# A change to a kernel

A Trainium2 kernel in raw Bass. Each change is traced through the code before it is run; then its result is given, and at the end why.

## The inputs

From the reference program:

~~~python
D_MODEL = 1024
BATCH = 1
SEQ = 512
DEPTH = 2
HEAD_DIM = 64
N_HEADS_A = D_MODEL // (2 * HEAD_DIM)
N_KV_GROUPS = 2
HEADS_PER_GROUP = N_HEADS_A // N_KV_GROUPS
A_WIDTH = N_HEADS_A * HEAD_DIM
KV_WIDTH = N_KV_GROUPS * HEAD_DIM
ROPE_DIM = HEAD_DIM // 4
ROPE_THETA = 500000.0
CMP_BLOCK = 32
CMP_STRIDE = 16
CMP_HIDDEN = 2 * HEAD_DIM
SEL_BLOCK = 64
SEL_TOPK = 16
WINDOW = 512
Q_CHUNK = 128
N_BRANCH = 3
CONV_WIDTH = 3
B_WIDTH = D_MODEL - A_WIDTH
P_IN = A_WIDTH + 6 * KV_WIDTH + N_BRANCH * N_HEADS_A + 3 * B_WIDTH
POOL_WINDOWS = (2, 4, 8, 16)
POOL_GROUP = D_MODEL // len(POOL_WINDOWS)
D_FF = 2816
N_EVEN = (DEPTH + 1) // 2
N_ODD = DEPTH // 2
EPS = 1e-6
NEG = -1e30
kernel_name = 'hybrid_nsa_shortconv_pool_macaron'
_drawn_inputs = setup_inputs
def setup_inputs(seed: int = 0) -> dict:
    key = jax.random.key(seed)
    ks = jax.random.split(key, 20)
    f32 = jnp.float32
    def nrm(k, shape, fan_in):
        return jax.random.normal(k, shape, f32) * (fan_in ** -0.5)
    def gain(k, shape):
        return 1.0 + 0.02 * jax.random.normal(k, shape, f32)
    x = jax.random.normal(ks[0], (BATCH, SEQ, D_MODEL), f32)
    positions = jnp.broadcast_to(jnp.arange(SEQ, dtype=jnp.int32), (BATCH, SEQ))
    return {
        'x': x,
        'positions': positions,
        'ffn_norm': gain(ks[1], (DEPTH, 2, D_MODEL)),
        'ffn_w_gate': nrm(ks[2], (DEPTH, 2, D_MODEL, D_FF), D_MODEL),
        'ffn_w_up': nrm(ks[3], (DEPTH, 2, D_MODEL, D_FF), D_MODEL),
        'ffn_w_down': nrm(ks[4], (DEPTH, 2, D_FF, D_MODEL), D_FF),
        'mix_norm': gain(ks[5], (DEPTH, D_MODEL)),
        'hyb_w_in': nrm(ks[6], (N_EVEN, D_MODEL, P_IN), D_MODEL),
        'hyb_q_norm': gain(ks[7], (N_EVEN, HEAD_DIM)),
        'hyb_k_norm': gain(ks[8], (N_EVEN, N_BRANCH, HEAD_DIM)),
        'hyb_cmp_pos': 0.02 * jax.random.normal(ks[9], (N_EVEN, 2, CMP_BLOCK, HEAD_DIM), f32),
        'hyb_cmp_w1': nrm(ks[10], (N_EVEN, 2, CMP_BLOCK * HEAD_DIM, CMP_HIDDEN), CMP_BLOCK * HEAD_DIM),
        'hyb_cmp_w2': nrm(ks[11], (N_EVEN, 2, CMP_HIDDEN, HEAD_DIM), CMP_HIDDEN),
        'hyb_conv_w': nrm(ks[12], (N_EVEN, CONV_WIDTH, B_WIDTH), CONV_WIDTH),
        'hyb_w_out': nrm(ks[13], (N_EVEN, A_WIDTH + B_WIDTH, D_MODEL), A_WIDTH + B_WIDTH),
        'pool_w': nrm(ks[14], (N_ODD, len(POOL_WINDOWS), POOL_GROUP, POOL_GROUP), POOL_GROUP),
        'pool_scale': 0.5 + 0.05 * jax.random.normal(ks[15], (N_ODD, D_MODEL), f32),
    }
def setup_inputs(seed=0):
    import zlib
    import numpy as np
    out = dict(_drawn_inputs(seed))
    spreads = {}
    factors = {'ffn_norm': 3.444,
     'hyb_q_norm': 8.0,
     'hyb_k_norm': 8.0,
     'hyb_cmp_pos': 8.0,
     'pool_scale': 8.0}
    for name, (base, spread) in spreads.items():
        noise = np.random.default_rng([zlib.crc32(name.encode()), seed]).standard_normal(out[name].shape)
        drawn = base * np.exp(spread * noise) if base else spread * noise
        out[name] = jnp.asarray(drawn.astype(out[name].dtype))
    for name, factor in factors.items():
        out[name] = (out[name] * factor).astype(out[name].dtype)
    return out
~~~

## The kernel

This version passes the check below. Parts that the changes do not touch are left out, as marked.

~~~python
from contextlib import ExitStack
import numpy as np
import concourse.bass as bass
from concourse import mybir
F32 = mybir.dt.float32
F32R = mybir.dt.float32r
BF16 = mybir.dt.bfloat16
I32 = mybir.dt.int32
ALU = mybir.AluOpType
ACT = mybir.ActivationFunctionType
AX_X = mybir.AxisListType.X
P = 128
T = 512
D = 1024
KD = D // P
# ... lines 16 to 18 left out
DH = 64
HEADS = 8
NQ = 4
NC = 31
NCP = 32
EPS = 1e-6
NEG = -1e30
TE = T + 16
# ... lines 27 to 43 left out
for ffn in range(4):
# ... lines 45 to 48 left out
    DMAS[U_LOOP + 4 * u] = 2
for u in range(KD):
    DMAS[U_OUT + u] = 3
def landed_by(n):
    return 16 * sum(DMAS[m] for m in range(n % 4, n + 1, 4))
# ... lines 54 to 59 stand in the diff
AUX = ["gains", "rows", "pos", "rot_ks", "rot_kw", "t_vs", "t_vw", "t_gates", "rot_q0", "rot_q1", "rot_q2", "w2", "rot_kc",
       "t_vc", "rot_q3"]
LAST_P = 24
OUT_AFTER = ((0, 1), (2, 3), (4, 5), (6, 7))
OUT_PARTS = ((0, 2), (2, 4), (4, 6), (6, 7), (7, 8))
R_FFN, R_MIX, R_PSC, R_CONV, R_QN, R_KN, R_POS, N_ROWS = 0, 32, 48, 56, 68, 69, 72, 104
C_ID, C_ONE, C_BLK, C_ROT, C_MASK = 0, 128, 256, 384, 512
C_CMASK = 640
C_FREQ = 768
C_VALID = 769
C_POOL = 770
N_CONST = C_POOL + 64
# ... lines 72 to 108 left out
def build(nc, A, out):
    with ExitStack() as ctx:
        def sb(name, shape, dt=F32, where=ctx):
            return where.enter_context(nc.sbuf_tensor(name, shape, dt))
        def sem(name):
            return ctx.enter_context(nc.semaphore(name))
        consts = sb("consts", [P, N_CONST])
        ident_b = sb("ident_b", [P, P], BF16)
        ones_r = sb("ones_r", [P, P], F32R)
        mask_b = sb("mask_b", [P, P + NQ * NCP], BF16)
        cols = sb("cols", [P, N_ROWS])
        x_t = sb("x_t", [P, KD * T])
        with ExitStack() as before_output:
            xg_hi = sb("xg_hi", [P, KD * T], F32R, before_output)
        out_rows = sb("out_rows", [P, NQ, D])
        xg_lo = sb("xg_lo", [P, KD * T], F32R)
        raw = sb("raw", [P, 4, KH2 * P])
        w_hi = sb("w_hi", [P, 2, KH2 * P], F32R)
        w_lo = sb("w_lo", [P, 2, KH2 * P], F32R)
        with ExitStack() as at_sums:
            ss_parts = sb("ss_parts", [P, 2, T], F32R, at_sums)
        work = sb("work", [P, 2, T])
        scratch = sb("scratch", [P, 4, T])
        work2, sq, ss, ms = (scratch[:, i, :] for i in range(4))
        rstd = sb("rstd", [P, T])
        cos_t = sb("cos_t", [P, TE])
# ... lines 135 to 145 stand in the diff
            act_hi = sb("act_hi", [P, KF * T], F32R, ffn_ctx)
            act_lo = sb("act_lo", [P, KF * T], F32R, ffn_ctx)
        with ExitStack() as mix_ctx:
            def mb(name, shape, dt=F32):
                return sb(name, shape, dt, mix_ctx)
            qf = mb("qf", [P, NQ * T])
# ... lines 152 to 177 left out
        with ExitStack() as pool_ctx:
            h_pad = sb("h_pad", [P, KD, TE], F32, pool_ctx)
            sums_v = [sb(f"sums_v{i}", [P, 2, TE], F32, pool_ctx) for i in range(2)]
            sums_p = [sb(f"sums_p{i}", [P, 2, TE], F32, pool_ctx) for i in range(2)]
        ps_s = ctx.enter_context(nc.psum_tensor("ps_s", [P, 4, T], F32))
        ps_y = ctx.enter_context(nc.psum_tensor("ps_y", [P, 2, T], F32))
        ps_stat = ctx.enter_context(nc.psum_tensor("ps_stat", [P, T], F32))
        ps_aux = ctx.enter_context(nc.psum_tensor("ps_aux", [P, T], F32))
        raw_landed = [sem(f"raw_landed{i}") for i in range(4)]
        const_landed = sem("const_landed")
# ... lines 188 to 194 stand in the diff
        rows_turned = sem("rows_turned")
        x_turned = sem("x_turned")
        consts_cast = sem("consts_cast")
        x_ready = sem("x_ready")
        xg_hi_ready = sem("xg_hi_ready")
        xg_lo_ready = sem("xg_lo_ready")
        sq_ready = sem("sq_ready")
        ss_step = sem("ss_step")
        ss_hi_ready = sem("ss_hi_ready")
        ss_lo_ready = sem("ss_lo_ready")
        stat_done = sem("stat_done")
        ms_ready = sem("ms_ready")
        root_ready = sem("root_ready")
# ... lines 208 to 210 left out
        a_ready = sem("a_ready")
        act_hi_ready = sem("act_hi_ready")
        act_lo_ready = sem("act_lo_ready")
        aux_done = sem("aux_done")
        aux_free = sem("aux_free")
        pos_ready = sem("pos_ready")
        pool_step = sem("pool_step")
        pos_landed = sem("pos_landed")
# ... lines 219 to 280 left out
        out_stored = sem("out_stored")
        ident = consts[:, C_ID:C_ID + P]
        ones = consts[:, C_ONE:C_ONE + P]
        block_ones = consts[:, C_BLK:C_BLK + P]
        rot = consts[:, C_ROT:C_ROT + P]
# ... lines 286 to 291 stand in the diff
            return STATS.index(name) - STATS.index("ks") + 1
        def turned_parts(slot_):
            if slot_:
                return pt_b[:, 0, :], pt_b[:, 1, :]
            return xg_hi[:, 4 * T:8 * T], xg_lo[:, 4 * T:8 * T]
# ... lines 297 to 300 left out
        def f32(ap):
            return ap.bitcast(F32)
# ... lines 303 to 305 left out
        def window_sum(tt, then, g, buffers):
# ... lines 307 to 312 left out
            then(tt(src[:, :, 16:32], src[:, :, 16:32],
                    consts[:, C_POOL + 16 * g:C_POOL + 16 * g + 16].unsqueeze(1).to_broadcast([P, 2, 16]), ALU.mult))
            return src
        def x_less_z(tt, g):
            x = x_t[:, 2 * g * T:(2 * g + 2) * T].rearrange("p (k t) -> p k t", k=2)
            return tt(x, x, h_pad[:, 2 * g:2 * g + 2, 16:TE], ALU.subtract)
# ... lines 319 to 326 stand in the diff
                    sp.dma_start(dst, src).then_inc(raw_landed[n % 4], 16)
            def slot(n, blocks=KD):
# ... lines 329 to 336 stand in the diff
            def load_down(ffn, i):
                for u in range(4):
# ... lines 339 to 346 stand in the diff
                    load_down(ffn, i)
            load_ffn(0)
            w_in = A["hyb_w_in"][0]
            for u, col in enumerate((COL_KS, COL_KW, COL_KC, COL_VC, COL_VS, COL_VW, COL_G)):
                load(U_MIX + u, 0, (slot(U_MIX + u), blocks_of(w_in[:, col:col + P])))
            for u in range(4):
                w1 = A["hyb_cmp_w1"][0, u // 2][(u % 2) * KD * P:(u % 2 + 1) * KD * P, :]
# ... lines 354 to 375 left out
            for first, end in OUT_PARTS:
                sp.wait_ge(out_copied, end)
                sp.dma_start(out[0, :, first * P:end * P].rearrange("(q p) f -> p q f", p=P),
                             out_rows[:, :, first * P:end * P]).then_inc(out_stored, 16)
            sp.wait_ge(out_stored, 16 * len(OUT_PARTS))
        @block.tensor
        def _(pe):
            mm = nc.tensor.matmul
            def three(bank, hi, lo, x_hi, x_lo, first, last, **kw):
                mm(bank, hi, x_hi, start=first, stop=False, **kw)
                mm(bank, hi, x_lo, start=False, stop=False, **kw)
                return mm(bank, lo, x_hi, start=False, stop=last, **kw)
            def stat(index, weights, source, cols_=T):
# ... lines 389 to 398 stand in the diff
                for place, k in enumerate(order):
                    if midway and place == midway[0]:
                        midway[1]()
                    if version is not None:
                        pe.wait_ge(xg_lo_ready, KD * XG_OF[version] + place + 1)
                    last_mm = three(bank, w_hi[:, n % 2, k * P:(k + 1) * P], w_lo[:, n % 2, k * P:(k + 1) * P],
                                    tile_of(x_hi, k0 + k), tile_of(x_lo, k0 + k),
                                    first and place == 0, last and place == BLOCKS[n] - 1)
                last_mm.then_inc(unit_done, 1)
            def up(ffn, version, i, peeled):
                for u in range(4):
# ... lines 410 to 422 stand in the diff
                    if h == 0:
                        pe.wait_ge(x_ready, KD * version_out + d - 1)
                    pe.wait_ge(act_lo_ready, KF * ffn + (h + 1) * KH2)
                    unit(n, i, ps_y[:, u // 2, :], act_hi, act_lo, k0=h * KH2, first=(h == 0), last=(h == 1))
# ... lines 427 to 429 left out
            def leave(d):
                pe.wait_ge(x_ready, KD * 6 + d + 1)
                at_least(pe, out_copied, d - 3)
                for q in range(NQ):
                    t = nc.tensor.transpose(ps_s[:, d % 4, q * P:(q + 1) * P], x_t[:, d * T + q * P:d * T + (q + 1) * P],
                                            ident)
                t.then_inc(out_turned, 1)
            def run_ffn(ffn, version, version_out):
                up(ffn, version, 0, True)
                with pe.Fori(1, KF // 2) as i:
                    up(ffn, version, i, False)
                with pe.Fori(0, KD // 2 - (ffn == 3)) as i:
# ... lines 442 to 467 stand in the diff
                unit(n, i, ps_y[:, 0, :] if p == LAST_P else ps_s[:, p % 4, :], xg_hi, xg_lo, **kw)
            def aux_start(name, i=0):
                pe.wait_ge(aux_free, AUX.index(name) + i)
            def head_stat(name, tile, i=0):
                pe.wait_ge(head_sq, head_tiles(name) + i)
                pe.wait_ge(ms_ready, STATS.index(name) + i)
                mm(ps_stat[:, :], block_ones, tile, start=True, stop=True).then_inc(stat_done, 1)
            def rotate(name, slot_, i=0):
                aux_start("rot_" + name, i)
                pe.wait_ge(gained, head_tiles(name) + i)
                mm(ps_aux[:, :], rot, work[:, slot_, :], start=True, stop=True).then_inc(aux_done, 1)
            def turn_vt(name, count, rows_):
# ... lines 480 to 484 left out
                t.then_inc(aux_done, 1)
            def compress(c):
# ... lines 487 to 489 left out
                for h in range(2):
                    n = U_W1 + 2 * c + h
                    pe.wait_ge(lo_ready, n + 1)
                    for k in range(KD):
                        at = (h * KD + k) * 2 * NCP
                        b_hi, b_lo = (pt_b[:, c, part + at:part + at + 2 * NCP].unsqueeze(1).to_broadcast([P, 4, 2 * NCP])
                                      for part in (0, 2 * T))
                        last_mm = three(ps_s[:, p % 4, 0:8 * NCP],
# ... lines 498 to 516 left out
            def project_four(b, i, extra=None):
                for u in range(4):
                    project(U_LOOP + 4 * b + u, i, 9 + 4 * b + u,
                            midway=(5, lambda: head_stat("q3" if b else "q0", sq[:, :], i)) if u == 1 else
# ... lines 521 to 533 left out
            for c in range(2):
                pe.wait_ge(hid_lo_ready, c + 1)
                last_mm = three(ps_aux[:, c * 2 * NCP:(c + 1) * 2 * NCP], w2_hi[:, c, :], w2_lo[:, c, :],
# ... lines 537 to 552 left out
            def scores(j, s):
# ... lines 554 to 560 left out
                for br in range(2):
# ... lines 562 to 564 left out
                    last_mm = mm(bank[:, 0:wide], query, k_lo[:, br, g, 0:wide], start=False, stop=True)
# ... lines 566 to 643 left out
            def from_attention(d):
                n = U_OUT + d
                for k in range(4):
                    last_mm = three(ps_s[:, 2 + d % 2, :], w_hi[:, n % 2, k * P:(k + 1) * P],
# ... lines 648 to 661 left out
            banks = [ps_s[:, 0, :], ps_s[:, 1, :], ps_s[:, 2, :], ps_s[:, 3, :], ps_y[:, 0, :], ps_y[:, 1, :],
                     ps_aux[:, :], ps_stat[:, :]]
            for u, g in enumerate(POOL_ORDER):
# ... lines 665 to 671 left out
                for o in range(2):
                    for k in range(2):
                        at = (2 * k + o) * P
                        last_mm = three(banks[2 * u + o], w_hi[:, n % 2, at:at + P], w_lo[:, n % 2, at:at + P],
# ... lines 676 to 681 left out
        def _(act):
            def copy(dst, src):
                return nc.scalar.copy(dst, src)
            def split(n, i=0):
                at_least(act, unit_done, n - 1 + 4 * i)
                act.wait_ge(raw_landed[n % 4], landed_by(n) + 16 * DMAS[n] * i)
                copy(w_hi[:, n % 2, 0:BLOCKS[n] * P], raw[:, n % 4, 0:BLOCKS[n] * P]).then_inc(hi_ready, 1)
            def xg_high(d, gain):
                nc.scalar.activation(tile_of(xg_hi, d), tile_of(x_t, d), ACT.Copy,
                                     scale=cols[:, bass.ds(gain + d, 1)]).then_inc(xg_hi_ready, 1)
            def take_x(version, d, gain, odd=None):
                at_least(act, ss_step, KD * version + d - 1)
                act.wait_ge(x_ready, KD * version + d + 1)
                if gain is not None:
                    xg_high(d, gain)
                nc.scalar.activation(square_of(d % 2 if odd is None else odd), tile_of(x_t, d),
                                     ACT.Square).then_inc(sq_ready, 1)
            def sums_high(version):
                act.wait_ge(ss_step, KD * (version + 1))
                copy(ss_parts[:, 0, :], ss[:, :]).then_inc(ss_hi_ready, 1)
            def root(name, width, cols_=T, i=0):
                index = STATS.index(name) + i
                act.wait_ge(stat_done, index + 1)
                at_least(act, root_ready, index)
                nc.scalar.activation(ms[:, 0:cols_], ps_stat[:, 0:cols_], ACT.Sqrt, scale=1.0 / width,
                                     bias=eps_col[:, :]).then_inc(ms_ready, 1)
            def up(ffn, b, i, first=False):
                for u in range(4):
# ... lines 710 to 715 left out
                    if u % 2 == 0:
                        act.wait_ge(gate_scaled, KF * ffn + f + 1)
                        nc.scalar.activation(work[:, u // 2, :], work[:, u // 2, :], ACT.Silu).then_inc(silu_ready, 1)
                    else:
                        act.wait_ge(a_ready, KF * ffn + f + 1)
                        copy(tile_of(act_hi, f), work[:, u // 2, :]).then_inc(act_hi_ready, 1)
            def down(ffn, version_out, gain, b, i, last=False):
                for u in range(4):
                    d = 2 * (b + i) + u // 2
                    n = U_FFN[ffn] + 2 * KF + 4 * b + u + 2
                    if n < U_END:
# ... lines 727 to 736 stand in the diff
                    up(ffn, 0, i)
                up(ffn, KF // 2 - 1, 0)
                if ffn == 0:
                    rope_tables()
                with act.Fori(0, KD // 2 - 1) as i:
# ... lines 742 to 774 stand in the diff
                nc.scalar.activation(dst, src, ACT.Square).then_inc(head_sq, 1)
            def split_keys(br):
                act.wait_ge(rope_ready, head_tiles("ks") + br)
                for g in range(2):
                    for h in range(2):
                        last = copy(k_hi[h * DH:(h + 1) * DH, br, g, :], work[g * DH:(g + 1) * DH, br, :])
                last.then_inc(k_hi_ready, 1)
            def odd_keys(c):
# ... lines 783 to 785 left out
                copy(e[DH:P, :, 0:T - 1], e[0:DH, :, 1:T]).then_inc(odd_ready, 1)
            def split_values(br):
                act.wait_ge(aux_done, AUX.index("t_vs") + br + 1)
                copy(v_hi[:, br, :], ps_aux[:, :]).then_inc(v_hi_ready, 1)
            def split_blocks(c):
                act.wait_ge(blk_step, 4 * (c + 1))
                copy(pt_b[:, c, 0:2 * T], qf[:, c * 2 * T:(c + 1) * 2 * T]).then_inc(blk_hi_ready, 1)
            def tanh(c):
                act.wait_ge(gelu_in, c + 1)
                nc.scalar.activation(hid[:, 1, c, :], hid[:, 1, c, :], ACT.Tanh, scale=0.7978845608028654).then_inc(gelu_tanh, 1)
            def split_hidden(c):
                act.wait_ge(hid_ready, c + 1)
                copy(hid_hi[:, c, :], hid[:, 0, c, :]).then_inc(hid_hi_ready, 1)
            def kc_square():
                square_in = kcv[:, 0, :]
                act.wait_ge(aux_free, AUX.index("w2") + 1)
# ... lines 802 to 945 left out
            banks = [ps_s[:, 0, :], ps_s[:, 1, :], ps_s[:, 2, :], ps_s[:, 3, :], ps_y[:, 0, :], ps_y[:, 1, :],
                     ps_aux[:, :], ps_stat[:, :]]
            def take_product(u):
                act.wait_ge(unit_done, U_POOL + u + 1)
                for o in range(2):
                    d = 2 * POOL_ORDER[u] + o
                    last = nc.scalar.activation(h_pad[:, d, 16:TE], banks[2 * u + o], ACT.Copy,
                                                scale=cols[:, R_PSC + d:R_PSC + d + 1])
# ... lines 954 to 983 left out
        def _(dve):
            tt = nc.vector.tensor_tensor
            stt = nc.vector.scalar_tensor_tensor
            ts = nc.vector.tensor_scalar
# ... lines 988 to 991 left out
                dve.wait_ge(dve_step, steps[0])
            def split(n, i=0):
                dve.wait_ge(hi_ready, n + 1 + 4 * i)
                size = BLOCKS[n] * P
# ... lines 996 to 1002 stand in the diff
                    at_least(dve, gained, head_tiles(name) - 1 + i)
                dve.wait_ge(ms_ready, STATS.index(name) + i + 1)
                nc.vector.reciprocal(dst, ms[:, 0:cols_]).then_inc(root_ready, 1)
            def xg_low(version, d, gain):
                place = tile_order(2).index(d) if version == 2 else d
                dve.wait_ge(xg_hi_ready, KD * XG_OF[version] + place + 1)
                stt(tile_of(xg_lo, d), tile_of(x_t, d), cols[:, bass.ds(gain + d, 1)], f32(tile_of(xg_hi, d)),
                    ALU.mult, ALU.subtract).then_inc(xg_lo_ready, 1)
            def up(ffn, version, b, i, first=False):
                for u in range(4):
                    n, f = U_FFN[ffn] + 4 * b + u, 2 * (b + i) + u // 2
# ... lines 1014 to 1021 stand in the diff
                        tt(work[:, u // 2, :], ps_s[:, u // 2, :], rstd[:, :], ALU.mult).then_inc(gate_scaled, 1)
                    else:
                        a = work[:, u // 2, :]
                        tt(work2[:, :], ps_s[:, 2 + u // 2, :], rstd[:, :], ALU.mult).then_inc(up_scaled, 1)
                        dve.wait_ge(silu_ready, KF * ffn + f + 1)
                        dve.wait_ge(up_scaled, KF * ffn + f + 1)
                        tt(a, a, work2[:, :], ALU.mult).then_inc(a_ready, 1)
                        dve.wait_ge(act_hi_ready, KF * ffn + f + 1)
                        tt(tile_of(act_lo, f), a, f32(tile_of(act_hi, f)), ALU.subtract).then_inc(act_lo_ready, 1)
            def leave(d):
                dve.wait_ge(out_turned, d + 1)
                nc.vector.tensor_copy(out_rows[:, :, d * P:(d + 1) * P],
                                      ps_s[:, d % 4, :].rearrange("p (q f) -> p q f", q=NQ)).then_inc(out_copied, 1)
            def down(ffn, version_out, gain, b, i):
                for u in range(4):
# ... lines 1037 to 1039 left out
                    if u % 2:
                        dve.wait_ge(unit_done, n + 1 + 4 * i)
                        stt(tile_of(x_t, d), ps_y[:, u // 2, :], 0.5, tile_of(x_t, d), ALU.mult,
                            ALU.add).then_inc(x_ready, 1)
                        if gain is not None:
                            xg_low(version_out, d, gain)
# ... lines 1046 to 1056 stand in the diff
                with dve.Fori(0, KD // 2 - 1) as i:
                    down(ffn, version_out, gain, 0, i)
                down(ffn, version_out, gain, KD // 2 - 1, 0)
            nc.vector.memset(eps_col[:, :], EPS)
# ... lines 1061 to 1082 stand in the diff
                bank = ps_y[:, 0, :] if p == LAST_P else ps_s[:, p % 4, :]
                tt(dst, bank[src_rows, :], rstd[src_rows, :], ALU.mult).then_inc(proj_scaled, 1)
            def gain_and_norm(name, gain, dst, cols_=T, i=0):
                dve.wait_ge(root_ready, STATS.index(name) + 1 + i)
                stt(dst, dst, cols[:, gain:gain + 1], ss[:, 0:cols_], ALU.mult, ALU.mult).then_inc(gained, 1)
            def rope(name, dst, i=0):
                dve.wait_ge(aux_done, AUX.index("rot_" + name) + 1 + i)
                dve.wait_ge(m1_ready, head_tiles(name) + i)
                tt(dst, ps_aux[:, :], sin_t[:, 0:T], ALU.mult).then_inc(aux_free, 1)
                dve.wait_ge(aux_free, AUX.index("rot_" + name) + 1 + i)
                tt(dst, dst, m1[:, :], ALU.add).then_inc(rope_ready, 1)
# ... lines 1094 to 1101 left out
            def values_low(br):
                dve.wait_ge(v_hi_ready, br + 1)
                tt(v_lo[:, br, :], ps_aux[:, :], f32(v_hi[:, br, :]), ALU.subtract).then_inc(aux_free, 1)
            def pairs_of(n, p, c):
                dve.wait_ge(unit_done, n + 1)
# ... lines 1107 to 1301 left out
            def output_low(j, pair):
# ... lines 1303 to 1305 left out
                rows_, at = slice(g * DH, (g + 1) * DH), bass.ds(j * T + c * 2 * P, 2 * P)
# ... lines 1307 to 1363 left out
            def add_mean(g, total):
                for o in range(2):
                    x = tile_of(x_t, 2 * g + o)
                    stt(x, total[:, o, 16:TE], 1.0 / (2 << g), x, ALU.mult, ALU.add).then_inc(x_ready, 1)
# ... lines 1368 to 1373 left out
            dve.wait_ge(root_ready, STATS.index("x4") + 1)
# ... lines 1375 to 1379 left out
            split(U_POOL + 5)
            pool_group(2)
            lows(1)
            dve.wait_ge(less_z, 1)
            add_mean(3, sums_p[1])
# ... lines 1385 to 1391 stand in the diff
        @block.gpsimd
        def _(pool):
            tt = nc.gpsimd.tensor_tensor
            ts = nc.gpsimd.tensor_scalar
            steps = [0]
            def then(ins):
                steps[0] += 1
                ins.then_inc(pool_step, 1)
# ... lines 1400 to 1406 stand in the diff
                    else:
                        pool.wait_ge(ss_step, KD * version + d)
                        tt(ss[:, :], ss[:, :], square_of(d), ALU.add).then_inc(ss_step, 1)
            def cosine(name, slot_, i=0):
                pool.wait_ge(gained, head_tiles(name) + i)
                at_least(pool, rope_ready, head_tiles(name) - 1 + i)
# ... lines 1413 to 1421 stand in the diff
                for part in PI_PARTS:
                    then(ts(step_, turns, part * many, None, ALU.mult))
                    then(tt(ang, ang, step_, ALU.subtract))
            ts(ang, ang, 3.1415925, -3.1415925, ALU.min, ALU.max).then_inc(turn_ready, 1)
            sums(1)
            nc.gpsimd.memset(prob[:, :, :].rearrange("p c (g t) -> p c g t", g=2)[:, :, :, T - 1:TE], 0.0).then_inc(mix_zeroed, 1)
            pool.wait_ge(trig_ready, 3)
            def blocks(c):
# ... lines 1430 to 1433 left out
                for g in range(2):
                    for a in range(2):
                        at = R_POS + 16 * c + 8 * a
                        tt(dst[:, g, 8 * a:8 * a + 8, :], e[:, g, :, a:a + NCP, 0],
                           cols[:, at:at + 8].unsqueeze(2).to_broadcast([P, 8, NCP]), ALU.add).then_inc(blk_step, 1)
            def blocks_low(c):
                pool.wait_ge(blk_step, 4 * (c + 1))
                pool.wait_ge(blk_hi_ready, c + 1)
                tt(pt_b[:, c, 2 * T:4 * T], qf[:, c * 2 * T:(c + 1) * 2 * T], f32(pt_b[:, c, 0:2 * T]),
                   ALU.subtract).then_inc(blk_lo_ready, 1)
# ... lines 1444 to 1497 left out
~~~

## The check

Each version is built for the chip and then run in the instruction-level simulator with its race detector on. The run must end, and the outputs must be finite and agree with the reference within bounds. A version can fail by a data race, a semaphore race, a deadlock, NaN or inf, wrong values, a read of memory that it has not written, or a refusal by the build. The simulator fills memory that was never written with NaN and refuses most reads of bytes that still belong to an earlier tile.

## Change 1, to the kernel above

~~~diff
--- before.py
+++ after.py
@@ -54,6 +54,8 @@
 XG_OF = {version: version for version in range(6)}
 POOL_ORDER = (0, 3, 1, 2)
 LATE = NQ
+COPY_ORDER = (0, 1, 4, 3, 2, 5, 6, 7)
+FIRST_ORDER = (1, 0, 2, 3, 4, 5, 6, 7)
 def tile_order(version):
     return [*range(LATE, KD - 1), *range(LATE), KD - 1] if version == 2 else [*range(KD)]
 STATS = ["x0", "x1", "ks", "kw", "q0", "q1", "q2", "kc", "q3", "x2", "x3", "x4", "x5"]
@@ -135,11 +137,13 @@
         sin_t = sb("sin_t", [P, TE])
         w2_raw = sb("w2_raw", [P, 2, 2, DH])
         half = sb("half", [P, 1])
+        token = sb("token", [P, 80])
+        sums_t, root_t, rstd_t = token[:, 0:8], token[:, 8:12], token[:, 12:16]
         ang, turns, step_ = sin_t[:, 0:T], cos_t[:, 0:T], ss[:, :]
         eps_col = sb("eps_col", [P, 1])
         with ExitStack() as once:
+            x_in = sb("x_in", [P, NQ, D], F32, once)
             rows = sb("rows", [N_ROWS, P], F32, once)
-            x_in = sb("x_in", [P, NQ, D], F32, once)
             pos_i = sb("pos_i", [1, T], I32, once)
             pos_f = sb("pos_f", [1, T], F32, once)
         with ExitStack() as ffn_ctx:
@@ -188,7 +192,11 @@
         gains_landed = sem("gains_landed")
         rows_landed = sem("rows_landed")
         w2_landed = sem("w2_landed")
-        x_landed = [sem(f"x_landed{i}") for i in range(NQ)]
+        x_landed = [sem(f"x_landed{i}") for i in range(2 * NQ)]
+        ident_landed = sem("ident_landed")
+        token_sq = sem("token_sq")
+        token_rstd = sem("token_rstd")
+        diag_ready = sem("diag_ready")
         hi_ready = sem("hi_ready")
         lo_ready = sem("lo_ready")
         unit_done = sem("unit_done")
@@ -286,6 +294,9 @@
         freq = consts[:, C_FREQ:C_FREQ + 1]
         def tile_of(tensor, d):
             return tensor[:, bass.ds(d * T, T)]
+        turned_banks = [ps_y[:, 0, :], ps_y[:, 1, :], ps_stat[:, :], ps_s[:, 3, :], ps_s[:, 1, :], ps_aux[:, :],
+                        ps_y[:, 0, :], ps_y[:, 1, :]]
+        squared_tokens = [work[:, 0, :], work[:, 1, :], *(scratch[:, i, :] for i in range(4)), rstd[:, :], cos_t[:, 0:T]]
         def square_of(d):
             return scratch[:, 1 - d % 2, :]
         def head_tiles(name):
@@ -319,8 +330,10 @@
         block = ctx.enter_context(nc.Block())
         @block.sync
         def _(sp):
-            for q in range(NQ):
-                sp.dma_start(x_in[:, q, :], A["x"][0, q * P:(q + 1) * P, :]).then_inc(x_landed[q], 16)
+            def load_x(h):
+                for q in range(NQ):
+                    sp.dma_start(x_in[:, q, h * T:(h + 1) * T],
+                                 A["x"][0, q * P:(q + 1) * P, h * T:(h + 1) * T]).then_inc(x_landed[NQ * h + q], 16)
             def load(n, i, *parts):
                 at_least(sp, lo_ready, n - 3 + 4 * i)
                 for dst, src in parts:
@@ -329,8 +342,8 @@
                 return raw[:, n % 4, 0:blocks * P].rearrange("p (k f) -> p k f", f=P)
             def blocks_of(w):
                 return w.rearrange("(k p) f -> p k f", p=P)
-            def load_up(ffn, i):
-                for u in range(4):
+            def load_up(ffn, i, units=range(4)):
+                for u in units:
                     n, f = U_FFN[ffn] + u, 2 * i + u // 2
                     w = A["ffn_w_up" if u % 2 else "ffn_w_gate"][ffn // 2, ffn % 2]
                     load(n, i, (slot(n), blocks_of(w[:, bass.ds(f * P, P)])))
@@ -339,8 +352,27 @@
                     n, d, h = U_FFN[ffn] + 2 * KF + u, 2 * i + u // 2, u % 2
                     w = A["ffn_w_down"][ffn // 2, ffn % 2]
                     load(n, i, (slot(n, KH2), blocks_of(w[h * KH2 * P:(h + 1) * KH2 * P, bass.ds(d * P, P)])))
+            def load_vectors():
+                sp.dma_start(consts[:, P:N_CONST], A["consts"][:, P:N_CONST]).then_inc(const_landed, 16)
+                sp.dma_start(rows[R_MIX:R_PSC, :], A["mix_norm"].rearrange("l (k p) -> (l k) p", p=P)).then_inc(rows_landed, 16)
+                sp.dma_start(rows[R_PSC:R_CONV, :], A["pool_scale"].rearrange("l (k p) -> (l k) p", p=P)).then_inc(rows_landed, 16)
+                sp.dma_start(rows[R_CONV:R_QN, :], A["hyb_conv_w"].rearrange("l i (k p) -> (l i k) p", p=P)).then_inc(rows_landed, 16)
+                for g in range(2):
+                    sp.dma_start(rows[R_QN:R_KN, g * DH:(g + 1) * DH], A["hyb_q_norm"]).then_inc(rows_landed, 16)
+                    sp.dma_start(rows[R_KN:R_POS, g * DH:(g + 1) * DH], A["hyb_k_norm"][0]).then_inc(rows_landed, 16)
+                sp.dma_start(rows[R_POS:N_ROWS, :], A["hyb_cmp_pos"].rearrange("l c (j e) d -> (l c j) (e d)", e=2)).then_inc(rows_landed, 16)
+                sp.dma_start(pos_i[:, :], A["positions"]).then_inc(pos_landed, 16)
+                for g in range(2):
+                    sp.dma_start(w2_raw[:, :, g, :], A["hyb_cmp_w2"][0].rearrange("c h d -> h c d")).then_inc(w2_landed, 16)
             def load_ffn(ffn):
-                load_up(ffn, 0)
+                if ffn == 0:
+                    load_x(0)
+                    load_up(0, 0, (0,))
+                    load_x(1)
+                    load_up(0, 0, (1, 2, 3))
+                    load_vectors()
+                else:
+                    load_up(ffn, 0)
                 with sp.Fori(1, KF // 2) as i:
                     load_up(ffn, i)
                 with sp.Fori(0, KD // 2) as i:
@@ -389,10 +421,27 @@
                 at_least(pe, ms_ready, index)
                 mm(ps_stat[:, 0:cols_], weights, source, start=True, stop=True).then_inc(stat_done, 1)
             def total_stat(version):
-                pe.wait_ge(ss_lo_ready, version + 1)
+                pe.wait_ge(ss_lo_ready, version)
                 at_least(pe, ms_ready, STATS.index(f"x{version}"))
                 mm(ps_stat[:, :], ones_r[:, :], ss_parts[:, 0, :], start=True, stop=False)
                 mm(ps_stat[:, :], ones_r[:, :], ss_parts[:, 1, :], start=False, stop=True).then_inc(stat_done, 1)
+            def first_unit():
+                for place, k in enumerate(FIRST_ORDER):
+                    if place == 2:
+                        turn_x(NQ - 1, range(4, KD - 1))
+                        for q in range(NQ):
+                            turn_x(q, (KD - 1,))
+                    hi, lo = (w[:, 0, k * P:(k + 1) * P] for w in (w_hi, w_lo))
+                    pe.wait_ge(xg_hi_ready, place + 1)
+                    if place == 0:
+                        pe.wait_ge(hi_ready, 1)
+                    mm(ps_s[:, 0, :], hi, tile_of(xg_hi, k), start=place == 0, stop=False)
+                    pe.wait_ge(xg_lo_ready, place + 1)
+                    mm(ps_s[:, 0, :], hi, tile_of(xg_lo, k), start=False, stop=False)
+                    if place == 0:
+                        pe.wait_ge(lo_ready, 1)
+                    last_mm = mm(ps_s[:, 0, :], lo, tile_of(xg_hi, k), start=False, stop=place == KD - 1)
+                last_mm.then_inc(unit_done, 1)
             def unit(n, i, bank, x_hi, x_lo, k0=0, first=True, last=True, version=None, midway=None):
                 pe.wait_ge(lo_ready, n + 1 + 4 * i)
                 order = range(BLOCKS[n]) if version is None else tile_order(version)
@@ -410,13 +459,32 @@
                     n, f = U_FFN[ffn] + u, 2 * i + u // 2
                     at_least(pe, up_scaled if u % 2 else gate_scaled, KF * ffn + f - 1)
                     fresh = peeled and u == 0
+                    if peeled and version == 0:
+                        if u == 0:
+                            first_unit()
+                            continue
+                        if u >= 2:
+                            pe.wait_ge(x_ready, COPY_ORDER.index(4 if u == 2 else 3) + 1)
                     unit(n, i, ps_s[:, (u % 2) * 2 + u // 2, :], xg_hi, xg_lo, version=version if fresh else None,
-                         midway=(4, lambda: total_stat(version)) if peeled and u == 1 else None)
-                    if fresh:
-                        if version == 0:
+                         midway=(4, lambda: total_stat(version)) if peeled and u == 1 and version else None)
+                    if peeled and version == 0:
+                        if u == 2:
+                            spread_rstd()
+                            turn_rows()
+                        if u == 3:
                             pe.wait_ge(aux_free, AUX.index("pos"))
                             pe.wait_ge(pos_ready, 1)
                             mm(ps_aux[:, :], ones[0:1, :], pos_f[0:1, :], start=True, stop=True).then_inc(aux_done, 1)
+            def spread_rstd():
+                pe.wait_ge(const_landed, 16)
+                pe.wait_ge(diag_ready, 1)
+                for q in range(NQ):
+                    last_mm = mm(ps_stat[:, q * P:(q + 1) * P], ones, work2[:, q * P:(q + 1) * P], start=True, stop=True)
+                last_mm.then_inc(stat_done, 1)
+            def turn_rows():
+                pe.wait_ge(rows_landed, 16 * 8)
+                pe.wait_ge(x_ready, COPY_ORDER.index(5) + 1)
+                nc.tensor.transpose(ps_aux[:, 0:N_ROWS], rows[:, :], ident[0:N_ROWS, 0:N_ROWS]).then_inc(aux_done, 1)
             def down(ffn, version_out, i, leaving=False):
                 for u in range(4):
                     n, d, h = U_FFN[ffn] + 2 * KF + u, 2 * i + u // 2, u % 2
@@ -442,26 +510,23 @@
                     down(ffn, version_out, i)
                 if ffn == 3:
                     down(ffn, version_out, KD // 2 - 1, leaving=True)
-            pe.wait_ge(const_landed, 16)
+            pe.wait_ge(ident_landed, 16)
             pe.wait_ge(gains_landed, 16)
             nc.tensor.transpose(ps_aux[:, 0:R_MIX], rows[0:R_MIX, :], ident[0:R_MIX, 0:R_MIX]).then_inc(aux_done, 1)
-            banks = [ps_s[:, 0, :], ps_s[:, 1, :], ps_s[:, 2, :], ps_s[:, 3, :], ps_y[:, 0, :], ps_y[:, 1, :],
-                     ps_stat[:, :], ps_s[:, 1, :]]
-            def turn_x(d, q):
-                return nc.tensor.transpose(banks[d][:, q * P:(q + 1) * P], x_in[:, q, d * P:(d + 1) * P], ident)
-            for q in range(NQ):
-                pe.wait_ge(x_landed[q], 16)
-                for d in range(KD - 1):
-                    turned = turn_x(d, q)
+            def turn_x(q, tiles):
+                pe.wait_ge(x_landed[NQ * (tiles[0] // 4) + q], 16)
+                for d in tiles:
+                    if d == 5 and q == 0:
+                        pe.wait_ge(aux_free, 1)
+                    if d >= 6 and q == 0:
+                        pe.wait_ge(x_ready, COPY_ORDER.index(d - 6) + 1)
+                    turned = nc.tensor.transpose(turned_banks[d][:, q * P:(q + 1) * P], x_in[:, q, d * P:(d + 1) * P], ident)
                     if q == NQ - 1:
                         turned.then_inc(x_turned, 1)
-            pe.wait_ge(x_ready, 2)
             for q in range(NQ):
-                turned = turn_x(KD - 1, q)
-            turned.then_inc(x_turned, 1)
-            pe.wait_ge(rows_landed, 16 * 8)
-            pe.wait_ge(aux_free, 1)
-            nc.tensor.transpose(ps_aux[:, 0:N_ROWS], rows[:, :], ident[0:N_ROWS, 0:N_ROWS]).then_inc(aux_done, 1)
+                turn_x(q, range(4))
+            for q in range(NQ - 1):
+                turn_x(q, range(4, KD - 1))
             run_ffn(0, 0, 1)
             def project(n, i, p, **kw):
                 at_least(pe, proj_scaled, p - 3 + 4 * i)
@@ -727,10 +792,31 @@
                         split(n, i)
                     if u % 2 and version_out < 6:
                         take_x(version_out, d, gain, u // 2)
+            def square_tokens(h, q):
+                act.wait_ge(x_landed[NQ * h + q], 16)
+                at = NQ * h + q
+                nc.scalar.activation(squared_tokens[at], x_in[:, q, h * T:(h + 1) * T], ACT.Square,
+                                     accum_out=sums_t[:, at:at + 1]).then_inc(token_sq, 1)
+            def first_high(d):
+                if d == 0:
+                    act.wait_ge(x_ready, 1)
+                else:
+                    act.wait_ge(x_turned, d + 1)
+                nc.scalar.activation(tile_of(xg_hi, d), turned_banks[d] if d else tile_of(x_t, 0), ACT.Copy,
+                                     scale=cols[:, R_FFN + d:R_FFN + d + 1]).then_inc(xg_hi_ready, 1)
+            def first_root():
+                for q in range(1, NQ):
+                    square_tokens(1, q)
+                act.wait_ge(ss_step, KD)
+                nc.scalar.activation(root_t, root_t, ACT.Sqrt, scale=1.0 / D, bias=eps_col[:, :]).then_inc(ms_ready, 1)
             def run_ffn(ffn, version, version_out, gain):
-                sums_high(version)
+                if version:
+                    sums_high(version)
                 split(U_FFN[ffn] + 2)
-                root(f"x{version}", D)
+                if version:
+                    root(f"x{version}", D)
+                else:
+                    first_root()
                 nc.scalar.preload_act_table(ACT.Silu)
                 up(ffn, 0, 0, first=True)
                 with act.Fori(1, KF // 2 - 1) as i:
@@ -742,33 +828,31 @@
                     down(ffn, version_out, gain, 0, i)
                 down(ffn, version_out, gain, KD // 2 - 1, 0)
             def rope_tables():
+                act.wait_ge(const_landed, 16)
+                copy(ones_r[:, :], ones)
+                copy(ident_b[:, :], ident).then_inc(consts_cast, 1)
+                copy(mask_b[:, :], consts[:, C_MASK:C_CMASK + NQ * NCP]).then_inc(consts_cast, 1)
                 act.wait_ge(turn_ready, 1)
                 nc.scalar.activation(turns, ang, ACT.Abs).then_inc(trig_ready, 1)
                 nc.scalar.activation(sin_t[:, 0:T], ang, ACT.Sin).then_inc(trig_ready, 1)
                 act.wait_ge(trig_ready, 2)
                 nc.scalar.activation(cos_t[:, 0:T], turns, ACT.Sin, scale=-1.0,
                                      bias=half[:, :]).then_inc(trig_ready, 1)
+            act.dma_start(consts[:, 0:P], A["consts"][:, 0:P]).then_inc(ident_landed, 16)
             act.dma_start(rows[R_FFN:R_MIX, :], A["ffn_norm"].rearrange("l h (k p) -> (l h k) p", p=P)).then_inc(gains_landed, 16)
-            act.dma_start(consts[:, :], A["consts"]).then_inc(const_landed, 16)
-            act.dma_start(rows[R_MIX:R_PSC, :], A["mix_norm"].rearrange("l (k p) -> (l k) p", p=P)).then_inc(rows_landed, 16)
-            act.dma_start(rows[R_PSC:R_CONV, :], A["pool_scale"].rearrange("l (k p) -> (l k) p", p=P)).then_inc(rows_landed, 16)
-            act.dma_start(rows[R_CONV:R_QN, :], A["hyb_conv_w"].rearrange("l i (k p) -> (l i k) p", p=P)).then_inc(rows_landed, 16)
-            for g in range(2):
-                act.dma_start(rows[R_QN:R_KN, g * DH:(g + 1) * DH], A["hyb_q_norm"]).then_inc(rows_landed, 16)
-                act.dma_start(rows[R_KN:R_POS, g * DH:(g + 1) * DH], A["hyb_k_norm"][0]).then_inc(rows_landed, 16)
-            act.dma_start(rows[R_POS:N_ROWS, :], A["hyb_cmp_pos"].rearrange("l c (j e) d -> (l c j) (e d)", e=2)).then_inc(rows_landed, 16)
-            act.dma_start(pos_i[:, :], A["positions"]).then_inc(pos_landed, 16)
-            for g in range(2):
-                act.dma_start(w2_raw[:, :, g, :], A["hyb_cmp_w2"][0].rearrange("c h d -> h c d")).then_inc(w2_landed, 16)
-            act.wait_ge(const_landed, 16)
-            copy(ones_r[:, :], ones)
+            for q in range(NQ - 1):
+                square_tokens(0, q)
             act.wait_ge(aux_free, 1)
-            for d in range(KD):
-                take_x(0, d, R_FFN)
-                if d in (0, 2):
-                    split(d // 2)
-            copy(ident_b[:, :], ident).then_inc(consts_cast, 1)
-            copy(mask_b[:, :], consts[:, C_MASK:C_CMASK + NQ * NCP]).then_inc(consts_cast, 1)
+            first_high(1)
+            first_high(0)
+            split(0)
+            first_high(2)
+            first_high(3)
+            square_tokens(0, NQ - 1)
+            square_tokens(1, 0)
+            for d in range(4, KD):
+                first_high(d)
+            split(1)
             run_ffn(0, 0, 1, R_MIX)
             def square(name, dst, src, i=0):
                 act.wait_ge(stat_done, STATS.index(name) + i)
@@ -996,7 +1080,7 @@
                 tt(w_lo[:, n % 2, 0:size], raw[:, n % 4, 0:size], f32(w_hi[:, n % 2, 0:size]),
                    ALU.subtract).then_inc(lo_ready, 1)
             def sums_low(version):
-                dve.wait_ge(ss_hi_ready, version + 1)
+                dve.wait_ge(ss_hi_ready, version)
                 tt(ss_parts[:, 1, :], ss[:, :], f32(ss_parts[:, 0, :]), ALU.subtract).then_inc(ss_lo_ready, 1)
             def invert(name, dst, cols_=T, i=0):
                 if name[0] != "x":
@@ -1014,8 +1098,13 @@
                     if first and u < 2:
                         if u == 0:
                             split(n + 3)
+                            if version == 0:
+                                dve.wait_ge(stat_done, 1)
+                                nc.vector.tensor_copy(rstd[:, :], ps_stat[:, :]).then_inc(root_ready, 1)
                     else:
                         split(n + 2, i)
+                        if first and u == 2 and version == 0:
+                            positions()
                     dve.wait_ge(unit_done, n + 1 + 4 * i)
                     dve.wait_ge(root_ready, STATS.index(f"x{version}") + 1)
                     if u % 2 == 0:
@@ -1046,11 +1135,42 @@
                     if version_out == 6 and b:
                         for o in OUT_AFTER[u]:
                             leave(o)
+            def copy_x(d):
+                dve.wait_ge(x_turned, d + 1)
+                nc.vector.tensor_copy(tile_of(x_t, d), turned_banks[d]).then_inc(x_ready, 1)
+            def first_low(d):
+                dve.wait_ge(xg_hi_ready, FIRST_ORDER.index(d) + 1)
+                stt(tile_of(xg_lo, d), turned_banks[d] if d else tile_of(x_t, 0), cols[:, R_FFN + d:R_FFN + d + 1], f32(tile_of(xg_hi, d)),
+                    ALU.mult, ALU.subtract).then_inc(xg_lo_ready, 1)
+            def first_rstd():
+                for d in COPY_ORDER[2:]:
+                    copy_x(d)
+                dve.wait_ge(token_sq, 2 * NQ)
+                tt(root_t, sums_t[:, 0:NQ], sums_t[:, NQ:2 * NQ], ALU.add).then_inc(ss_step, KD)
+                dve.wait_ge(pos_landed, 16)
+                nc.vector.tensor_copy(pos_f[:, :], pos_i[:, :]).then_inc(pos_ready, 1)
+                dve.wait_ge(ms_ready, 1)
+                nc.vector.reciprocal(rstd_t, root_t).then_inc(token_rstd, 1)
+                dve.wait_ge(token_rstd, 1)
+                for q in range(NQ):
+                    last = ts(work2[:, q * P:(q + 1) * P], ident, rstd_t[:, q:q + 1], None, ALU.mult)
+                last.then_inc(diag_ready, 1)
+            def positions():
+                dve.wait_ge(aux_done, AUX.index("rows") + 1)
+                nc.vector.tensor_copy(cols[:, R_MIX:N_ROWS], ps_aux[:, R_MIX:N_ROWS]).then_inc(aux_free, 1)
             def run_ffn(ffn, version, version_out, gain):
-                sums_low(version)
+                if version:
+                    sums_low(version)
                 split(U_FFN[ffn] + 2)
-                invert(f"x{version}", rstd[:, :])
+                if version:
+                    invert(f"x{version}", rstd[:, :])
+                else:
+                    first_rstd()
                 up(ffn, version, 0, 0, first=True)
+                if version == 0:
+                    dve.wait_ge(const_landed, 16)
+                    dve.wait_ge(aux_done, AUX.index("pos") + 1)
+                    ts(ang, ps_aux[:, :], freq, None, ALU.mult).then_inc(aux_free, 1)
                 with dve.Fori(1, KF // 2 - 1) as i:
                     up(ffn, version, 0, i)
                 up(ffn, version, KF // 2 - 1, 0)
@@ -1061,22 +1181,15 @@
             then(nc.vector.memset(half[:, :], float(np.pi / 2)))
             dve.wait_ge(aux_done, 1)
             nc.vector.tensor_copy(cols[:, 0:R_MIX], ps_aux[:, 0:R_MIX]).then_inc(aux_free, 1)
-            banks = [ps_s[:, 0, :], ps_s[:, 1, :], ps_s[:, 2, :], ps_s[:, 3, :], ps_y[:, 0, :], ps_y[:, 1, :],
-                     ps_stat[:, :], ps_s[:, 1, :]]
-            for d in range(KD):
-                dve.wait_ge(x_turned, d + 1)
-                nc.vector.tensor_copy(tile_of(x_t, d), banks[d]).then_inc(x_ready, 1)
-                if d:
-                    xg_low(0, d - 1, R_FFN)
-                if d in (1, 3):
-                    split(d // 2)
-            xg_low(0, KD - 1, R_FFN)
-            dve.wait_ge(pos_landed, 16)
-            nc.vector.tensor_copy(pos_f[:, :], pos_i[:, :]).then_inc(pos_ready, 1)
-            dve.wait_ge(aux_done, AUX.index("rows") + 1)
-            nc.vector.tensor_copy(cols[:, R_MIX:N_ROWS], ps_aux[:, R_MIX:N_ROWS]).then_inc(aux_free, 1)
-            dve.wait_ge(aux_done, AUX.index("pos") + 1)
-            ts(ang, ps_aux[:, :], freq, None, ALU.mult).then_inc(aux_free, 1)
+            copy_x(0)
+            first_low(1)
+            first_low(0)
+            split(0)
+            first_low(2)
+            copy_x(1)
+            for d in range(3, KD):
+                first_low(d)
+            split(1)
             run_ffn(0, 0, 1, R_MIX)
             def scaled(n, p, dst, src_rows=slice(0, P), i=0):
                 dve.wait_ge(unit_done, n + 1 + 4 * i)
@@ -1385,7 +1498,7 @@
             lows(2)
             lows(3)
             for d in range(KD // 2, KD):
-                dve.wait_ge(sq_ready, KD * 5 + d + 1)
+                dve.wait_ge(sq_ready, KD * 4 + d + 1)
                 dve.wait_ge(ss_step, KD * 5 + d)
                 tt(ss[:, :], ss[:, :], square_of(d), ALU.add).then_inc(ss_step, 1)
             run_ffn(3, 5, 6, None)
@@ -1400,7 +1513,7 @@
                 pool.wait_ge(pool_step, steps[0])
             def sums(version, tiles=KD):
                 for d in range(tiles):
-                    pool.wait_ge(sq_ready, KD * version + d + 1)
+                    pool.wait_ge(sq_ready, KD * (version - 1) + d + 1)
                     if d == 0:
                         at_least(pool, stat_done, STATS.index(f"x{version}"))
                         nc.gpsimd.tensor_copy(ss[:, :], square_of(d)).then_inc(ss_step, 1)
@@ -1413,9 +1526,7 @@
                 tt(m1[:, :], work[:, slot_, :], cos_t[:, 0:T], ALU.mult).then_inc(m1_ready, 1)
             nc.gpsimd.memset(sin_t[:, T:TE], 0.0)
             then(nc.gpsimd.memset(cos_t[:, T:TE], 0.0))
-            sums(0)
             pool.wait_ge(aux_free, AUX.index("pos") + 1)
-            pool.wait_ge(stat_done, 1)
             for many in (1024.0, 1.0):
                 then(ts(turns, ang, 1.0 / (2 * np.pi * many), ROUND, ALU.mult, ALU.add))
                 then(ts(turns, turns, ROUND, None, ALU.subtract))
~~~

### Trace

1. Hunks in order.
 - `COPY_ORDER` and `FIRST_ORDER` are added.
 - `token` [P,80] is added (320 B), and `x_in` moves ahead of `rows` in `once`.
 - `x_landed` grows to 8 semaphores. `ident_landed`, `token_sq`, `token_rstd` and `diag_ready` are new.
 - `turned_banks` maps tiles 0..7 to ps_y0, ps_y1, ps_stat, ps_s3, ps_s1, ps_aux, ps_y0, ps_y1. `squared_tokens` lists eight dump buffers.
 - SP loads x in halves and takes over the vector loads.
 - PE gains `first_unit`, `spread_rstd`, `turn_rows` and a lazy `turn_x`.
 - ACT gains `square_tokens`, `first_high` and `first_root`, and the casts move into `rope_tables`.
 - DVE gains `copy_x`, `first_low`, `first_rstd` and `positions`.
 - The counts of `ss_hi_ready`, `ss_lo_ready` and `sq_ready` drop by one version. Pool loses `sums(0)` and a `stat_done` wait.

2. x_turned order. PE runs `turn_x(q, range(4))` for q=0..3, and q=3 raises x_turned to 1..4 for tiles 0..3. Tiles 4..6 run for q=0..2 without increments. Inside `first_unit` at place 2, `turn_x(3, range(4, 7))` gives 5..7 and tile 7 gives 8. `x_turned, d + 1` therefore names tile d each time.

3. Bank reuse.
 - Tile 6 overwrites ps_y0 after `x_ready` >= 1. Only `copy_x(0)` read tile 0 there, since `first_high(0)` and `first_low(0)` read `x_t`.
 - Tile 7 overwrites ps_y1 after x_ready >= 2. DVE runs `first_low(1)`, `first_low(0)`, `split(0)`, `first_low(2)`, `copy_x(1)`, so the second increment follows `first_low(1)`, which had waited for ACT's `first_high(1)`. All readers are finished.
 - Tile 5 goes to ps_aux after `aux_free` >= 1, the gains copy.

4. Can ACT and DVE read one bank together? The skill page PSUM — Partial Sum Buffer says two engines on the same bank and quadrant collide even as two readers. For d >= 1 `first_low(d)` waits for `xg_hi_ready` at `FIRST_ORDER.index(d) + 1`: tile 1 at 1, tile 2 at 3, tile 7 at 8, matching ACT's order 1,0,2,...,7. Every `copy_x(d)` for d >= 1 comes after its `first_low(d)` on DVE. No pair overlaps.

5. Units against leftover tiles. Unit 0 writes ps_s0 and unit 1 writes ps_s2; neither bank holds a tile. Unit 2 writes ps_s1, which held tile 4: `COPY_ORDER.index(4) + 1` = 3, and the copies run 0,1,4, so the third is tile 4. Unit 3 writes ps_s3 (tile 3) at 4. `turn_rows` overwrites ps_aux at `COPY_ORDER.index(5) + 1` = 6. `spread_rstd` overwrites ps_stat (tile 2, fifth copy) after `diag_ready`, which DVE raises after all copies.

6. Does `first_unit` lose its partial sum to the interleaved transposes? They write ps_s1, ps_aux, ps_y0 and ps_y1, and `first_mm` clears only its own bank. ps_s0 is started once, at place 0, and stays intact.

7. Deadlock walk, first part.
 - PE place 0 needs xg_hi 1, hi 1, xg_lo 1 and lo 1. ACT's first_high(1), first_high(0), split(0) need only x_turned 2, x_ready 1 and raw data. DVE reaches split(0) after xg_hi 2.
 - Place 2 needs x_ready 2, for which DVE needs xg_hi 3, that is x_turned 3, already there.
 - first_high(4..7) need x_turned 5..8, given by PE before place 2 computes. Unit 0 ends.

8. Second part.
 - ACT's split(2) needs unit_done 1, then `first_root` squares the remaining tokens and waits `ss_step` 8. DVE copies, waits `token_sq` 8 and adds with `then_inc(ss_step, KD)`, giving 8.
 - ACT's sqrt raises ms_ready to 1; DVE inverts and builds the diagonal. PE meanwhile runs units 1 and 2 on lo_ready 2 and 3, then spreads.
 - DVE's split(3) needs ACT's split(3), for which unit_done 2 exists; the ACT lines of that branch are left out. DVE copies `rstd` after stat_done 1 and scales.
 - At u=2 DVE calls `positions()`: aux_done is 2 and aux_free becomes 2. PE computes unit 3 before waiting on aux_free 2, so no cycle forms. The pos matmul makes aux_done 3, and the frequency product makes aux_free 3.

9. Counters. stat_done, ms_ready and root_ready each rise once for x0, through the spread, `first_root` and the `rstd` copy. x_ready, xg_hi_ready and xg_lo_ready rise 8 times. ss_step reaches 8 on DVE. Pool's first step in `sums(1)` waits stat_done 1, which follows it. sq_ready now starts with version 1, and both printed waits drop by KD; any wait in left-out lines cannot be read. rows_landed is 3+4+1 = 8 DMAs.

10. Is an increment of 8 legal on a compute instruction? The Trainium skill's overview page writes "compute semaphores by 1". That may state the usual step rather than a refusal, and no printed line settles it. It stays the main residual doubt.

11. Does `total_stat(1)` overwrite ps_stat while DVE copies it to rstd? It waits ms_ready 1, which precedes that copy, but also `ss_lo_ready` 1, from `sums_low(1)` later on DVE. Ordered.

12. Overlays. `once` lies under `act_hi`, 2048 B per tile. x_in covers tiles 0..7 (16384 B); rows, pos_i and pos_f fall in tiles 8..10. The first `act_hi` write needs a_ready 1, hence unit_done 1, after every transpose, and token_sq 8 precedes the scaling. rows is last read by `turn_rows` in the first trip, while tile 8 is written four trips later. The swap is what makes this late read safe. `ss_parts` shares bytes with `work`, but no version 0 sum uses it.

13. Dump buffers. work, work2, sq, ss, ms, rstd and cos_t[:,0:T] receive squares. DVE reuses work2, work and rstd after token_sq 8. Pool writes cos_t and ss after aux_free 3, later on DVE. Its memset of cos_t[:, T:TE] is disjoint.

14. Constants. PE's transposes wait `ident_landed`. DVE's use of ident follows aux_done 1 from PE. PE waits const_landed before ones; DVE waits it before freq; ACT waits it before casting. `ones_r` has no increment, but total_stat(1) reaches it through ss_lo_ready, ss_hi_ready and ACT's sums_high(1), which follows rope_tables. cols and eps_col reach ACT through aux_free 1. `first_low(0)` reads x_t through ACT's wait on x_ready 1, so the same-engine read is covered.

15. Values. Token q*128+p has halves in columns q and 4+q of sums_t. Their sum over D, sqrt and reciprocal give rstd per partition. ones.T @ diag puts each token's value in every partition of its column. In fp32 this is one product plus zeros.

16. Operands. `first_low` has one PSUM and one SBUF tensor plus an SBUF scalar; ACT reads PSUM legally; the transposes stay fp32. token adds 320 B; the SBUF total cannot be formed from the printed lines.

17. Nothing found fails. The riskiest new access is tile 7 over ps_y1, closed by `pe.wait_ge(x_ready, COPY_ORDER.index(d - 6) + 1)` with `copy_x(1)` placed after `first_low(1)`. A pass is forecast, with doubt left on the increment of 8 and on unseen lines.

Verdict before the run: it passes the check (chance of passing: 83 in 100).

### Result

The version passed the check. It also gave the right result on a Trainium2 chip.

## Why change 1 passed

A near version failed with a data race:

~~~text
RaceCondition: Single-core race (core 0)
WRITE(act_hi) without proper synchronization with prior op READ(rows) which is PE instruction #110, but this WRITE is only synchronized with PE instructions through #109.
Prior Instruction I-724 :  PE Matmult wait:S[x_ready]>=6 out=[dt.float32@ps_aux_set:[[512, 128], [1, 104]]] in=[dt.float32@consts_set:[[834, 104], [1, 104]], dt.float32@rows_set:[[128, 104], [1, 128]]] start_tensor_calc=True stop_tensor_calc=True is_transpose=True tile_size=(128, 128) tile_position=(0, 0)  update:S[aux_done]++1
[cut]
~~~

From that version to this one:

~~~diff
--- before.py
+++ after.py
@@ -143,6 +143,6 @@
         eps_col = sb("eps_col", [P, 1])
         with ExitStack() as once:
+            x_in = sb("x_in", [P, NQ, D], F32, once)
             rows = sb("rows", [N_ROWS, P], F32, once)
-            x_in = sb("x_in", [P, NQ, D], F32, once)
             pos_i = sb("pos_i", [1, T], I32, once)
             pos_f = sb("pos_f", [1, T], F32, once)
~~~

The change moves the last read of `rows` past the first matmul units. `turn_rows()` now runs after unit 2, in the same `up` trip that makes the first writes of `act_hi`. `once` is closed before `ffn_ctx` opens, so both use the same bytes.

With `rows` first, it would occupy bytes 0 to 511, inside tile 0 of `act_hi` (2048 B per tile). ACT writes that tile after `a_ready` 1, which depends on `unit_done` 2 and, through `rstd`, on `stat_done` from `spread_rstd()`. `turn_rows()` is issued after that. The message says this: the write is synchronized through PE #109, likely the last spread matmul, while the transpose of `rows` is #110.

With `x_in` first it fills 16384 B, tiles 0 to 7, and `rows` begins in tile 8. That tile is written at trip i = 4, after units that follow the transpose on PE. All reads of `x_in` end before tile 0 is written: the transposes lie inside or before unit 0, and the squares precede `token_sq` 8.

In the old kernel `rows` also lay first, but its transpose stood before `run_ffn(0, 0, 1)`, so every `unit_done` covered it. The deciding rule, from the message, is that an overwrite must be ordered after the earlier read.

The trace in hindsight. Step 12 decided it: it places `x_in` in tiles 0 to 7 and `rows` behind it, and states that the swap makes the late read safe. No step that the verdict rests on is false. Step 16 is too wide in one place: for d = 0 `first_low` reads `tile_of(x_t, 0)`, so both of its tensors lie in SBUF, which is harmless. Step 12's "unit_done 1" understates what the first `act_hi` write waits for, `unit_done` 2, but the conclusion holds. Step 17 ranks the bank `ps_y1` as riskiest, though the near run failed at step 12's place.

The pass and the chip run settle step 10's doubt for this kernel: `then_inc(ss_step, KD)` is accepted. They also show that the space in step 16 sufficed. Step 8 (ACT's `split(3)`) and step 9 (other `sq_ready` waits) rested on left-out lines.

To carry over. When a change moves the last read of a start-up buffer past the first compute units, find which tile of the later overlay shares its bytes, and check that this tile's first write waits for that read, or for something its engine completes after it.
